# A change to a kernel

A Trainium2 kernel in Tile for eight cores. Each change is traced through the code before it is run; then its result is given, and at the end why.

## The inputs

From the reference program:

~~~python
D_MODEL = 1024
BATCH = 1
SEQ = 1024
DEPTH = 2
HEAD_DIM = 64
ROPE_THETA = 10000.0
EPS = 1e-6
N_MIXERS = 2
DIL_GROUPS = ((128, 1), (512, 4), (2048, 16))
N_DIL_GROUPS = len(DIL_GROUPS)
DIL_HEADS = D_MODEL // HEAD_DIM
DIL_WIDTH = DIL_HEADS * HEAD_DIM
DIL_IN = 3 * N_DIL_GROUPS * DIL_WIDTH + DIL_WIDTH
DIFF_HEADS = D_MODEL // HEAD_DIM // 2
DIFF_QK_DIM = HEAD_DIM
DIFF_V_DIM = 2 * HEAD_DIM
DIFF_WIDTH = DIFF_HEADS * DIFF_V_DIM
DIFF_QK_WIDTH = 2 * DIFF_HEADS * DIFF_QK_DIM
DIFF_IN = 2 * DIFF_QK_WIDTH + 2 * DIFF_WIDTH
Q_BLOCK = 128
N_DIL_LAYERS = (DEPTH + 1) // 2
N_DIFF_LAYERS = DEPTH // 2
kernel_name = "hybrid_dilated_diff_attention_trunk"
_drawn_inputs = setup_float32
def setup_float32(seed: int = 0) -> dict:
    key = jax.random.key(0)
    ks = jax.random.split(key, 12)
    f32 = jnp.float32
    x = jax.random.normal(ks[0], (BATCH, SEQ, D_MODEL), f32)
    norm_pre = 1.0 + 0.05 * jax.random.normal(ks[1], (DEPTH, D_MODEL), f32)
    norm_post = 1.0 + 0.05 * jax.random.normal(ks[2], (DEPTH, D_MODEL), f32)
    dil_w_in = jax.random.normal(ks[3], (N_DIL_LAYERS, D_MODEL, DIL_IN), f32) * D_MODEL ** -0.5
    dil_w_out = jax.random.normal(ks[4], (N_DIL_LAYERS, DIL_WIDTH, D_MODEL), f32) * DIL_WIDTH ** -0.5
    diff_w_in = jax.random.normal(ks[5], (N_DIFF_LAYERS, D_MODEL, DIFF_IN), f32) * D_MODEL ** -0.5
    diff_w_out = jax.random.normal(ks[6], (N_DIFF_LAYERS, DIFF_WIDTH, D_MODEL), f32) * DIFF_WIDTH ** -0.5
    diff_lambda_q1 = 0.1 * jax.random.normal(ks[7], (N_DIFF_LAYERS, DIFF_QK_DIM), f32)
    diff_lambda_k1 = 0.1 * jax.random.normal(ks[8], (N_DIFF_LAYERS, DIFF_QK_DIM), f32)
    diff_lambda_q2 = 0.1 * jax.random.normal(ks[9], (N_DIFF_LAYERS, DIFF_QK_DIM), f32)
    diff_lambda_k2 = 0.1 * jax.random.normal(ks[10], (N_DIFF_LAYERS, DIFF_QK_DIM), f32)
    diff_subln = 1.0 + 0.05 * jax.random.normal(ks[11], (N_DIFF_LAYERS, DIFF_V_DIM), f32)
    return {"x": x, "norm_pre": norm_pre, "norm_post": norm_post,
            "dil_w_in": dil_w_in, "dil_w_out": dil_w_out,
            "diff_w_in": diff_w_in, "diff_w_out": diff_w_out,
            "diff_lambda_q1": diff_lambda_q1, "diff_lambda_k1": diff_lambda_k1,
            "diff_lambda_q2": diff_lambda_q2, "diff_lambda_k2": diff_lambda_k2,
            "diff_subln": diff_subln}
def setup_float32(seed=0):
    import zlib
    import numpy as np
    out = dict(_drawn_inputs(seed))
    spreads = {}
    factors = {'diff_lambda_q2': 23.962,
     'diff_lambda_k2': 46.168,
     'diff_lambda_q1': 8.0,
     'diff_lambda_k1': 8.0}
    for name, (base, spread) in spreads.items():
        noise = np.random.default_rng([zlib.crc32(name.encode()), seed]).standard_normal(out[name].shape)
        drawn = base * np.exp(spread * noise) if base else spread * noise
        out[name] = __import__('jax').numpy.asarray(drawn.astype(out[name].dtype))
    for name, factor in factors.items():
        out[name] = (out[name] * factor).astype(out[name].dtype)
    return out
def setup_inputs():
    return {k: jnp.asarray(v).astype(jnp.bfloat16) for k, v in setup_float32(0).items()}
~~~

## The kernel

This version passes the check below.

~~~python
import heapq
import math
import numpy as np
import ml_dtypes
import concourse.bass as bass
from concourse import mybir
BF = mybir.dt.bfloat16
F32 = mybir.dt.float32
AF = mybir.ActivationFunctionType
ALU = mybir.AluOpType
EPS = 1e-6
GROUPS = [list(range(8))]
LAMBDA_INIT = 0.8 - 0.6 * math.exp(-0.3)
SCALE = 0.125
SQ_MAX = 1.845e19
MS_MAX = 3.4028235e38 / 256.0
def input_shard_spec():
    return {}
def _tables():
    f = 10000.0 ** (-np.arange(0, 64, 2, dtype=np.float32) / 64.0)
    pos = np.arange(1024, dtype=np.float32)
    ang = (f[:, None] * pos[None, :]).astype(np.float32)
    p = np.arange(128)
    cos = np.cos(ang)[p % 32]
    sin = np.sin(ang)[p % 32] * np.where((p % 64) < 32, -1.0, 1.0)[:, None]
    rope = np.stack([cos, sin], 1)
    own = np.zeros((8, 128, 2, 128), np.float32)
    for c in range(8):
        tok = np.concatenate([256 * q + 32 * c + np.arange(32) for q in range(4)])
        own[c] = rope[:, :, tok]
    k = p[:, None]
    q = p[None, :]
    m = np.zeros((128, 4, 128), np.float32)
    m[:, 0] = k <= q
    m[:, 1] = k >= q
    m[:, 2] = (k % 4 == q % 4) & (k // 4 <= q // 4)
    m[:, 3] = k % 4 == q % 4
    ident = np.eye(128, dtype=np.float32)
    swap = np.zeros((128, 128), np.float32)
    swap[p, p ^ 32] = 1.0
    fold = ((k % 32) == (q % 32)).astype(np.float32)
    sel = np.zeros((4, 128), np.float32)
    sel[p // 32, p] = 1.0
    hl = np.zeros((8, 4, 128), np.float32)
    for b in range(4):
        hl[b, b] = hl[4 + b, b] = 1.0
    return rope, own, m, ident, swap, fold, sel, hl
class Net:
    def __init__(self, tc, ins, out):
        self.tc, self.nc, self.ins, self.out = tc, tc.nc, ins, out
        self.now, self.queue, self.seq, self.busy, self.done = 0.0, [], 0, False, set()
    def defer(self, delay, fn, *args):
        self.seq += 1
        heapq.heappush(self.queue, (self.now + delay, self.seq, fn, args))
    def pop(self):
        due, _, fn, args = heapq.heappop(self.queue)
        self.now = max(self.now, due)
        self.busy = True
        fn(*args)
        self.busy = False
    def tick(self, us):
        self.now += us
        if not self.busy:
            while self.queue and self.queue[0][0] <= self.now:
                self.pop()
    def need(self, key):
        assert not self.busy
        while key not in self.done:
            self.pop()
    def flush(self):
        while self.queue:
            self.pop()
    def rstd(self, src_ap, n, tag):
        nc, sm = self.nc, self.small
        v = sm.tile([128, n], F32, tag="rs_v" + tag, bufs=2, name="rs_v")
        self.rstd_ins = nc.vector.tensor_scalar_add(v[:], src_ap, EPS)
        r = sm.tile([128, n], F32, tag="rs_r" + tag, bufs=2, name="rs_r")
        nc.gpsimd.tensor_tensor(r[:], v[:], self.mhalf[:, 0:n], op=ALU.pow)
        return r
    def pt_tile(self, shape, name):
        return self.big.tile(shape, BF, tag="pT", bufs=12, name=name)
    def slot(self, name):
        return self.big.tile([128, 1024], BF, tag="U", bufs=42, name=name)
    def pj(self):
        return self.ps.tile([128, 512], F32, tag="pj", bufs=6, name="pj")
    def pjb(self, shape):
        return self.ps.tile(shape, BF, tag="pj", bufs=6, name="pjb")
    def prologue(self):
        nc, tc, ins = self.nc, self.tc, self.ins
        rope, own, m, ident, swap, fold, sel, hl = _tables()
        b16 = ml_dtypes.bfloat16
        con, big = self.con, self.big
        t = lambda a, n: nc.inline_tensor(np.ascontiguousarray(a), name=n)
        d_rope = t(rope.reshape(128, 2048).astype(b16), "c_rope")
        d_own = t(own.reshape(1024, 256).astype(b16), "c_own")
        d_mask = t(m.reshape(128, 512).astype(b16), "c_mask")
        d_idsw = t(np.concatenate([ident, swap], 1).astype(b16), "c_idsw")
        d_fold = t(fold.astype(np.float32), "c_fold")
        d_sel = t(sel.astype(b16), "c_sel")
        d_hl = t(hl.reshape(8, 512).astype(b16), "c_hl")
        self.x = [None] * 8
        xv = ins["x"][0].rearrange("(t p) d -> p t d", p=128)
        def load_x(tt):
            self.x[tt] = self.slot("x%d" % tt)
            nc.sync.dma_start(self.x[tt][:], xv[:, tt, :])
        load_x(0)
        self.idsw = con.tile([128, 256], BF, name="idsw")
        self.ident, self.swap = self.idsw[:, 0:128], self.idsw[:, 128:256]
        nc.sync.dma_start(self.idsw[:], d_idsw[:])
        load_x(1)
        rows = con.tile([8, 128], BF, name="rows")
        self.hl = con.tile([8, 4, 128], BF, name="hl")
        nc.sync.dma_start(rows[0:8, :], ins["norm_pre"][0].rearrange("(k p) -> k p", p=128))
        pid = nc.sync.partition_id()
        self.w0 = {}
        wv = ins["dil_w_in"][0].rearrange("(k p) c -> p k c", p=128)
        colbase = {"gate": 9216}
        for g in range(3):
            colbase["q%d" % g] = 1024 * g
            colbase["k%d" % g] = 3072 + 1024 * g
            colbase["v%d" % g] = 6144 + 1024 * g
        def load_w0(name):
            w = self.slot("w0" + name)[:].rearrange("p (k c) -> p k c", k=8)
            self.w0[name] = w
            nc.sync.dma_start(w, wv[:, :, bass.ds(pid * 128 + colbase[name], 128)])
        load_x(2)
        load_x(3)
        load_w0("v0")
        nc.sync.dma_start(self.hl[:], d_hl[:].rearrange("k (b e) -> k b e", b=4))
        load_w0("k0")
        self.rope = con.tile([128, 2, 1024], BF, name="rope")
        nc.sync.dma_start(self.rope[:, :, 0:512], d_rope[:].rearrange("p (a t) -> p a t", a=2)[:, :, 0:512])
        load_w0("q0")
        self.mask = con.tile([128, 4, 128], BF, name="mask")
        nc.sync.dma_start(self.mask[:], d_mask[:].rearrange("p (a t) -> p a t", a=4))
        for n in ("v1", "k1", "q1", "v2"):
            load_w0(n)
        load_x(4)
        load_x(5)
        load_w0("k2")
        load_x(6)
        load_w0("q2")
        load_x(7)
        load_w0("gate")
        nc.sync.dma_start(self.rope[:, :, 512:1024], d_rope[:].rearrange("p (a t) -> p a t", a=2)[:, :, 512:1024])
        row1 = con.tile([1, 128], BF, name="row1")
        nc.sync.dma_start(row1[:], ins["diff_subln"][0:1, :])
        self.row1 = row1
        self.own = con.tile([128, 2, 128], BF, name="own")
        nc.sync.dma_start(self.own[:], d_own[bass.ds(pid * 128, 128), :].rearrange("p (a t) -> p a t", a=2))
        self.xr = con.tile([128, 4, 256], BF, name="xr")
        xo = ins["x"][0].rearrange("(q c t) (j e) -> c j t q e", q=4, c=8, t=32, j=4)
        for j in range(4):
            nc.sync.dma_start(self.xr[32 * j:32 * j + 32], xo[bass.ds(pid, 1), j, :, :, :].rearrange("o t q e -> (o t) q e"))
        brow = con.tile([4, 3, 256], BF, name="brow")
        for i, v in enumerate((ins["norm_post"][0], ins["norm_pre"][1], ins["norm_post"][1])):
            nc.sync.dma_start(brow[:, i, :], v.rearrange("(j e) -> j e", j=4))
        sel_t = con.tile([4, 128], BF, name="sel")
        nc.sync.dma_start(sel_t[:], d_sel[:])
        self.fold = con.tile([128, 128], F32, name="fold")
        nc.sync.dma_start(self.fold[:], d_fold[:])
        lrow = con.tile([1, 4, 64], BF, name="lrow")
        for i, n in enumerate(("diff_lambda_q1", "diff_lambda_k1", "diff_lambda_q2", "diff_lambda_k2")):
            nc.sync.dma_start(lrow[:, i, :], ins[n][0:1, :])
        wov = ins["dil_w_out"][0].rearrange("(k p) c -> p k c", p=128)
        self.wo0 = []
        for r in range(8):
            self.wo0.append(self.slot("wo0_%d" % r))
            nc.sync.dma_start(self.wo0[r][:], wov[:, r, :])
        self.ones = con.tile([1, 128], BF, name="ones")
        nc.vector.memset(self.ones[:], 1.0)
        self.mhalf = con.tile([128, 4], F32, name="mhalf")
        nc.gpsimd.memset(self.mhalf[:], -0.5)
        self.one = con.tile([1, 1], F32, name="one")
        nc.vector.memset(self.one[:], 1.0)
        self.ones64 = con.tile([128, 64], BF, name="ones64")
        nc.vector.memset(self.ones64[:], 1.0)
        pt = self.pjb([128, 8])
        nc.tensor.transpose(pt[:], rows[:], self.ident[0:8, 0:8])
        g0 = con.tile([128, 8], BF, name="g0")
        nc.vector.tensor_copy(g0[:], pt[:])
        self.g0 = self.pt_tile([128, 8, 128], "g0x")
        nc.gpsimd.tensor_copy(self.g0[:], g0[:].unsqueeze(2).to_broadcast([128, 8, 128]))
        self.brow, self.sel_t, self.lrow = brow, sel_t, lrow
    def load_l1(self, part):
        nc, ins, big = self.nc, self.ins, self.big
        w1v = ins["diff_w_in"][0].rearrange("(k p) c -> p k c", p=128)
        wo1v = ins["diff_w_out"][0].rearrange("(k p) c -> p k c", p=128)
        for n in part:
            src, base = (wo1v, 0) if n == "o" else (w1v, {"k": 1024, "q": 0, "v": 2048, "g": 3072}[n])
            self.w1[n] = []
            if n in "go":
                half = big.tile([128, 4, 1024], BF, tag="T", bufs=2, name="w1t" + n)
                nc.sync.dma_start(half[:, 0:2, :], src[:, 0:2, base:base + 1024])
                nc.sync.dma_start(half[:, 2:4, :], src[:, 2:4, base:base + 1024])
                self.w1[n] = [half[:, k, :] for k in range(4)]
            for k in range(len(self.w1[n]), 8):
                w = self.slot("w1%s%d" % (n, k))
                nc.sync.dma_start(w[:], src[:, k, base:base + 1024])
                self.w1[n].append(w[:])
    def late_consts(self):
        nc, con = self.nc, self.con
        self.gb = con.tile([128, 3, 256], BF, name="gb")
        for i, w in ((0, 2), (2, 1)):
            p = self.pj()
            nc.tensor.matmul(p[:, 0:256 * w], self.sel_t[:], self.brow[:, i:i + w, :].rearrange("p a e -> p (a e)"), start=True, stop=True)
            nc.scalar.copy(self.gb[:, i:i + w, :].rearrange("p a e -> p (a e)"), p[:, 0:256 * w])
        p = self.pj()
        nc.tensor.matmul(p[:, 0:256], self.ones[:], self.lrow[:].rearrange("p a e -> p (a e)"), start=True, stop=True)
        lv = self.work.tile([128, 4, 64], F32, tag="f2", bufs=2, name="lv")
        nc.vector.tensor_copy(lv[:].rearrange("p a e -> p (a e)"), p[:, 0:256])
        ls = con.tile([128, 2], F32, name="ls")
        lj = self.work.tile([128, 64], F32, tag="ot", bufs=3, name="lj")
        for i in range(2):
            nc.vector.scalar_tensor_tensor(lj[:], lv[:, 2 * i, :], 1.0, lv[:, 2 * i + 1, :], op0=ALU.mult, op1=ALU.mult, accum_out=ls[:, i:i + 1])
        pt = self.pjb([128, 1])
        nc.tensor.transpose(pt[:], self.row1[:], self.ident[0:1, 0:1])
        self.sub = con.tile([128, 1], F32, name="sub")
        nc.vector.tensor_scalar_mul(self.sub[:], pt[:], 0.5 * 0.5 ** 0.5 * (1.0 - LAMBDA_INIT))
        le = con.tile([128, 2], F32, name="le")
        nc.scalar.activation(le[:], ls[:], AF.Exp)
        self.nlam = con.tile([128, 1], F32, name="nlam")
        nc.vector.scalar_tensor_tensor(self.nlam[:], le[:, 1:2], -LAMBDA_INIT, le[:, 0:1], op0=ALU.add, op1=ALU.subtract)
    def norm_x(self, tt):
        nc = self.nc
        h, b = tt // 4, tt % 4
        x = self.x[tt][:]
        junk = self.work.tile([128, 1024], BF, tag="junkx", bufs=1, name="junk")
        ms = self.msx[h][:, b:b + 1]
        nc.scalar.activation(junk[:], x, AF.Square, scale=1.0 / 32.0, accum_out=ms)
    def norm_r(self, h):
        nc, sm = self.nc, self.small
        r = self.rt[h]
        v = sm.tile([128, 4], F32, tag="rxv", bufs=2, name="rxv")
        nc.vector.tensor_scalar_add(v[:], self.msx[h][:], EPS)
        nc.gpsimd.tensor_tensor(r[:, 0:4], v[:], self.mhalf[:, 0:4], op=ALU.pow)
        hl = sm.tile([128, 8], BF, tag="rhl", bufs=2, name="rhl")
        nc.vector.tensor_copy(hl[:, 0:4], r[:, 0:4])
        nc.vector.tensor_tensor(hl[:, 4:8], r[:, 0:4], hl[:, 0:4], op=ALU.subtract)
        def bcast():
            pt = self.pjb([8, 128])
            nc.tensor.transpose(pt[:], hl[:], self.ident)
            rT = sm.tile([8, 128], BF, tag="rT", bufs=2, name="rT")
            nc.vector.tensor_copy(rT[:], pt[:])
            self.tick(0.1)
            self.defer(0.8, spread, rT)
        def spread(rT):
            p = self.pj()
            for b in range(4):
                nc.tensor.matmul(p[:, 128 * b:128 * b + 128], self.hl[:, b, :], rT[:], start=True, stop=True)
            t = self.rope[:, :, 512 * h:512 * h + 512]
            with self.tc.high_priority():
                nc.vector.tensor_tensor(t, t, p[:].unsqueeze(1).to_broadcast([128, 2, 512]), op=ALU.mult)
            self.done.add("spread%d" % h)
            rb = self.rb[h] = self.work.tile([128, 512], F32, tag="rb", bufs=1, name="rb")
            nc.scalar.copy(rb[:], p[:])
            self.tick(0.3)
            self.defer(1.4, perm, rb)
        def perm(rb):
            pp = self.pj()
            for b in range(4):
                nc.tensor.matmul(pp[:, b:b + 1], rb[0:1, :].rearrange("p (i r) -> p r i", r=4)[:, b, :], self.one[:], start=True, stop=True)
            nc.vector.tensor_copy(r[:, 4:8], pp[:, 0:4])
            self.done.add("perm%d" % h)
            self.tick(0.2)
        self.defer(1.9 if h == 0 else 3.0, bcast)
    def fold_g0(self, name, eng):
        w = self.w0[name]
        eng.tensor_tensor(w, w, self.g0[:], op=ALU.mult)
    def norm_xt(self, tt):
        nc = self.nc
        h, b = tt // 4, tt % 4
        pt = self.pjb([128, 8, 128])
        for k in range(8):
            nc.tensor.transpose(pt[:, k, :], self.x[tt][:, 128 * k:128 * k + 128], self.ident)
        dst = self.uT[h][:, :, 128 * b:128 * b + 128]
        if tt in (0, 2, 3, 5, 7):
            nc.vector.tensor_copy(dst, pt[:])
        else:
            nc.scalar.copy(dst, pt[:])
        self.tick(0.53)
    def cols(self, g, ap, b):
        if g == 0:
            return ap[:, 128 * b:128 * b + 128]
        return ap.rearrange("p (i r) -> p r i", r=4)[:, b, :]
    def proj_v(self, h, g, pre=None):
        nc = self.nc
        p = self.pj()
        for b in range(4):
            if pre is not None:
                pre(b)
            for k in range(8):
                nc.tensor.matmul(p[:, 128 * b:128 * b + 128], self.cols(g, self.uT[h][:, k, :], b), self.w0["v%d" % g][:, k, :], start=(k == 0), stop=(k == 7))
            if b < 3:
                self.tick(0.48)
        assert g == 0 or "perm%d" % h in self.done
        r = self.rt[h][:, 0:4] if g == 0 else self.rt[h][:, 4:8]
        nc.vector.tensor_tensor(self.v0[h][g][:], p[:].rearrange("p (b e) -> p b e", b=4), r.unsqueeze(2).to_broadcast([128, 4, 128]), op=ALU.mult)
        self.tick(0.48)
    def rope_apply(self, dst, psum, cos, sin, view, after=None):
        nc = self.nc
        sb = self.work.tile([128, 512], BF, tag="rp_sb", bufs=2, name="rp_sb")
        nc.scalar.copy(sb[:], psum[:])
        t1 = self.work.tile([128, 512], BF, tag="rp_t1", bufs=2, name="rp_t1")
        nc.vector.tensor_tensor(view(t1[:]), view(sb[:]), cos, op=ALU.mult)
        def fin():
            pr = self.pj()
            nc.tensor.matmul(pr[:], self.swap, sb[:], start=True, stop=True)
            t2 = self.work.tile([128, 512], BF, tag="rp_t2", bufs=2, name="rp_t2")
            nc.vector.tensor_tensor(view(t2[:]), view(pr[:]), sin, op=ALU.mult)
            nc.vector.tensor_tensor(dst, t1[:], t2[:], op=ALU.add)
            self.tick(0.22)
            if after is not None:
                after()
        self.defer(1.0, fin)
    def proj_qk(self, h, n, g, after=None):
        nc = self.nc
        p = self.pj()
        for k in range(8):
            nc.tensor.matmul(p[:], self.w0["%s%d" % (n, g)][:, k, :], self.uT[h][:, k, :], start=(k == 0), stop=(k == 7))
            if k % 2 == 1 and k < 7:
                self.tick(0.43)
        assert "spread%d" % h in self.done
        s = slice(512 * h, 512 * h + 512)
        dst = (self.q0 if n == "q" else self.k0)[h][g]
        self.rope_apply(dst, p, self.rope[:, 0, s], self.rope[:, 1, s], lambda a: a, after)
        self.tick(0.43)
    def proj_gate(self, h):
        nc = self.nc
        p = self.pj()
        for k in range(8):
            nc.tensor.matmul(p[:], self.w0["gate"][:, k, :], self.uT[h][:, k, :], start=(k == 0), stop=(k == 7))
            if k % 2 == 1 and k < 7:
                self.tick(0.43)
        t = self.work.tile([128, 512], F32, tag="f2", bufs=2, name="gt0")
        nc.vector.tensor_tensor(t[:], p[:], self.rb[h][:], op=ALU.mult)
        self.sg0[h] = self.silu2(t[:], [128, 512], "sg0")
        self.tick(0.43)
    def silu2(self, p, shape, tag):
        nc = self.nc
        th = self.work.tile([128, 512], BF, tag="th", bufs=2, name="th")
        nc.scalar.activation(th[:], p, AF.Tanh, scale=0.5)
        sg = self.work.tile(shape, BF, tag=tag, bufs=2, name="sg")
        nc.vector.scalar_tensor_tensor(sg[:], th[:], 1.0, p, op0=ALU.add, op1=ALU.mult)
        return sg
    def att0_unit(self, h, g, kind, after=None):
        nc = self.nc
        prev = kind == "prev"
        bs = [b for b in range(4) if not (prev and g == 0 and h == 0 and b == 0)]
        lo = 128 * bs[0]
        sc = [self.pj(), self.pj()]
        def key(b):
            if not prev:
                return h, b
            if g == 0:
                return (h, b - 1) if b else (h - 1, 3)
            return h - 1, b
        for b in bs:
            kh, kb = key(b)
            for hh in range(2):
                r = slice(64 * hh, 64 * hh + 64)
                nc.tensor.matmul(sc[hh][:, 128 * b:128 * b + 128], self.cols(g, self.k0[kh][g][r, :], kb), self.cols(g, self.q0[h][g][r, :], b), start=True, stop=True)
        pT = self.pt_tile([128, 2, 512], "pT")
        for hh in range(2):
            nc.scalar.activation(pT[:, hh, lo:], sc[hh][:, lo:], AF.Exp, scale=SCALE)
        mi = (2 if g == 2 else 0) + (1 if prev else 0)
        for hh in range(2):
            v = pT[:, hh, lo:].rearrange("p (b e) -> p b e", e=128)
            nc.vector.tensor_tensor(v, v, self.mask[:, mi:mi + 1, :].to_broadcast([128, len(bs), 128]), op=ALU.mult)
        first = g == 0 and not prev
        last = g == 2 and (prev or h == 0)
        self.tick(0.55)
        def pv():
            if first:
                self.ov[h] = [self.ps.tile([128, 512], F32, tag="ov", bufs=2, name="ov%d" % i) for i in range(2)]
            num, den = self.ov[h]
            for b in bs:
                kh, kb = key(b)
                for o, lhs in ((num, lambda hh: self.v0[kh][g][:, kb, 64 * hh:64 * hh + 64]), (den, lambda hh: self.ones64[:])):
                    for hh in range(2):
                        nc.tensor.matmul(self.cols(g, o[64 * hh:64 * hh + 64, :], b), lhs(hh), pT[:, hh, 128 * b:128 * b + 128], start=first and b == 0, stop=last and b == 3, tile_position=(0, 64 * hh))
            self.tick(0.55)
            if last:
                self.l0_fin(h)
        self.defer(2.4, pv)
    def l0_att(self, h, g):
        def run():
            self.att0_unit(h, g, "own")
            if g == 0 or h == 1:
                self.defer(1.0, self.att0_unit, h, g, "prev")
        self.defer(1.6, run)
    def l0_fin(self, h):
        with self.tc.high_priority():
            self.l0_fin_(h)
        self.defer(4.7 if h else 14.0, self.mid, h)
    def l0_fin_(self, h):
        nc, tc = self.nc, self.tc
        yt = self.work.tile([128, 512], BF, tag="yt", bufs=1, name="yt")
        den = self.work.tile([128, 512], F32, tag="f2", bufs=2, name="den")
        rc = self.small.tile([128, 16], F32, tag="rc", bufs=2, name="rc")
        rec = self.work.tile([128, 512], F32, tag="f2", bufs=2, name="rec")
        blk = lambda a: a.rearrange("p (c j) -> p c j", j=32)
        num, dn = self.ov[h]
        nc.vector.transpose(den[:], dn[:])
        nc.vector.reciprocal(rc[:], blk(den[:])[:, :, 0])
        nc.vector.transpose(blk(rec[:]), rc[:].unsqueeze(2).to_broadcast([128, 16, 32]))
        nc.vector.scalar_tensor_tensor(yt[:], num[:], 0.5, rec[:], op0=ALU.mult, op1=ALU.mult)
        ys = self.work.tile([128, 8, 64], BF, tag="ys", bufs=1, name="ys")
        tv = lambda a: a.rearrange("w (p s t) -> w p s t", p=2, s=8)
        nc.vector.tensor_tensor(ys[:].rearrange("w s (p t) -> w p s t", p=2), tv(yt[:]), tv(self.sg0[h][:]), op=ALU.mult)
        ya = self.ya[h]
        with tc.collective(replica_groups=GROUPS, shared_outs=[ya[:]], sems=1) as cc:
            inc = cc.remote_dma_broadcast_einops(ya[:], ys[:], remote_sem=cc.sems[0], rearrange="R P S F -> S P R F")
            cc.wait_inc(cc.sems[0], inc, acquire=[ya[:]])
    def mean_sq(self, aps, tag, delay, then, side=None):
        nc, tc = self.nc, self.tc
        n = len(aps)
        ss = self.small.tile([128, n], F32, tag="ss" + tag, bufs=2, name="ss")
        with tc.high_priority():
            for i, a in enumerate(aps):
                junk = self.work.tile([128, 256], BF, tag="junk", bufs=2, name="junkq")
                nc.scalar.activation(junk[:], a, AF.Square, scale=1.0 / 32.0, accum_out=ss[:, i:i + 1])
        def fin():
            with tc.high_priority():
                pf = self.pj()
                nc.tensor.matmul(pf[:, 0:n], self.fold[:], ss[:], start=True, stop=True)
                r = self.rstd(pf[:, 0:n], n, tag)
                if side is not None:
                    with tc.issue_after(self.rstd_ins.ins):
                        side()
                self.tick(0.15)
                then(r)
        self.defer(delay, fin)
    def outproj(self, lhs, wo, po, width):
        nc = self.nc
        for r in range(8):
            for j in range(4):
                nc.tensor.matmul(po[32 * j:32 * j + 32, :], lhs(r), wo[r][:, 256 * j:256 * j + 256], start=(r == 0), stop=(r == 7), tile_position=(0, 32 * j))
    def mid(self, h):
        nc, tc = self.nc, self.tc
        po = self.pj()
        for q in range(2):
            self.outproj(lambda r: self.ya[h][:, r, 32 * q:32 * q + 32], self.wo0, po[:, 256 * q:256 * q + 256], 256)
            self.tick(1.1)
        h1 = self.h1[h]
        g3 = lambda i: self.gb[:, i:i + 1, :].to_broadcast([128, 2, 256])
        u = self.work.tile([128, 2, 256], BF, tag="u1", bufs=1, name="u1")
        pt = {}
        def post(r):
            for q in range(2):
                nc.vector.scalar_tensor_tensor(h1[:, q, :], pg[:, q, :], r[:, q:q + 1], self.xr[:, 2 * h + q, :], op0=ALU.mult, op1=ALU.add)
            hg = self.work.tile([128, 2, 256], F32, tag="f2", bufs=2, name="hg")
            self.mean_sq([h1[:, 0, :], h1[:, 1, :]], "m", 2.6, lambda r: pre(r, hg),
                         side=lambda: nc.vector.tensor_tensor(hg[:], h1[:], g3(1), op=ALU.mult))
            self.done.add("fold2_%d" % h)
        def pre(r, hg):
            nc.vector.tensor_scalar_mul(u[:, 0, :], hg[:, 0, :], r[:, 0:1])
            nc.scalar.mul(u[:, 1, :], hg[:, 1, :], r[:, 1:2])
            self.done.add("fold3_%d" % h)
            self.defer(1.6, trans)
        def trans():
            pt = self.pjb([128, 4, 128])
            for q in range(2):
                for c in range(2):
                    nc.tensor.transpose(pt[:, 2 * q + c, :], u[:, q, 128 * c:128 * c + 128], self.ident)
            with tc.high_priority():
                nc.vector.tensor_copy(self.u1T[h][:], pt[:].rearrange("p (q c) (j t) -> p q c j t", q=2, j=4))
            self.tick(0.3)
            self.done.add("u1T%d" % h)
        pg = self.work.tile([128, 2, 256], F32, tag="f2", bufs=2, name="pg")
        self.mean_sq([po[:, 0:256], po[:, 256:512]], "m", 1.2, post,
                     side=lambda: nc.vector.tensor_tensor(pg[:], po[:].rearrange("p (q e) -> p q e", q=2), g3(0), op=ALU.mult))
    def l1_chunk(self, h, n):
        nc = self.nc
        p = self.pj()
        for m in range(8):
            for k in range(8):
                nc.tensor.matmul(p[:, 64 * m:64 * m + 64], self.w1[n][k][:, 128 * m:128 * m + 128], self.u1T[h][:, :, k % 2, k // 2, :], start=(k == 0), stop=(k == 7))
            if m < 7:
                self.tick(0.27)
        return p
    def l1_proj(self, h, order):
        nc = self.nc
        v3 = lambda a: a.rearrange("p (m t) -> p m t", m=8)
        own = lambda i: self.own[:, i:i + 1, 64 * h:64 * h + 64].to_broadcast([128, 8, 64])
        for n in order:
            p = self.l1_chunk(h, n)
            if n == "g":
                continue
            src = self.work.tile([128, 8, 64], BF, tag="src" + n, bufs=1, name="src" + n)
            flat = src[:].rearrange("p m t -> p (m t)")
            if n == "v":
                nc.scalar.copy(flat, p[:])
                self.l1_send(h, n, src)
            else:
                self.rope_apply(flat, p, own(0), own(1), v3, after=lambda n=n, src=src: self.l1_send(h, n, src))
            self.tick(0.27)
    def l1_send(self, h, n, src):
        tc = self.tc
        dst = {"k": self.kT, "q": self.qT, "v": self.vT}[n][h]
        with tc.collective(replica_groups=GROUPS, shared_outs=[dst[:]], sems=1) as cc:
            inc = cc.remote_dma_broadcast_einops(dst[:], src[:], remote_sem=cc.sems[0], rearrange="R P S (q t) -> S P q R t", sizes={"q": 2})
            cc.wait_inc(cc.sems[0], inc, acquire=[dst[:]])
        self.defer(4.0 if n == "v" else 4.6, self.done.add, n + "T%d" % h)
    def l1_gate(self, h):
        p = self.l1_chunk(h, "g")
        self.sg1[h] = self.silu2(p[:], [128, 512], "sg1")
        self.tick(0.27)
    def tile1(self, ap, b):
        return ap.rearrange("d q r t -> d (q r t)")[:, 128 * b:128 * b + 128]
    def l1_vt(self, h):
        nc = self.nc
        pt = self.pjb([128, 4, 128])
        for b in range(4):
            nc.tensor.transpose(pt[:, b, :], self.tile1(self.vT[h], b), self.ident)
        nc.vector.tensor_copy(self.v1[:, 4 * h:4 * h + 4, 0:128], pt[:])
        self.tick(0.3)
    def l1_scores(self, h, kt):
        nc = self.nc
        b0 = max(0, kt - 4 * h)
        kh, kb = kt // 4, kt % 4
        sc = [self.pj(), self.pj()]
        qv = self.qT[h][:].rearrange("d q r t -> d (q r t)")
        lo = 128 * b0
        for s in range(2):
            r = slice(64 * s, 64 * s + 64)
            nc.tensor.matmul(sc[s][:, lo:], self.tile1(self.kT[kh][r], kb), qv[r, lo:], start=True, stop=True)
        pT = self.pt_tile([128, 2, 512], "p1T")
        lo = 128 * b0
        for s in range(2):
            nc.scalar.activation(pT[:, s, lo:], sc[s][:, lo:], AF.Exp, scale=SCALE)
        if kt >= 4 * h:
            v = pT[:, :, lo:lo + 128]
            nc.vector.tensor_tensor(v, v, self.mask[:, 0:1, :].to_broadcast([128, 2, 128]), op=ALU.mult)
        self.p1[h][kt] = pT
        self.tick(0.3)
    def l1_pv(self, h, b, pTs, pc):
        nc = self.nc
        o = self.ps.tile([128, 2, 256], F32, tag="ov", bufs=2, name="oq")
        n = 4 * h + b + 1
        for s in range(2):
            for kt in range(n):
                nc.tensor.matmul(o[:, s, 0:129], pTs[kt][:, s, 128 * b:128 * b + 128], self.v1[:, kt, 0:129], start=(kt == 0), stop=(kt == n - 1))
        self.tick(0.14 * n)
        sm, wk = self.small, self.work
        with self.tc.high_priority(None if h else 0):
            r = sm.tile([128, 2], F32, tag="r1", bufs=3, name="r1")
            nc.vector.reciprocal(r[:], o[:, :, 128:129].rearrange("p s e -> p (s e)"))
            rl = sm.tile([128, 1], F32, tag="rl", bufs=3, name="rl")
            nc.vector.tensor_tensor(rl[:], r[:, 1:2], self.nlam[:], op=ALU.mult)
            t = wk.tile([128, 128], F32, tag="ot", bufs=3, name="ot")
            nc.scalar.mul(t[:], o[:, 0, 0:128], r[:, 0:1])
            od = wk.tile([128, 128], F32, tag="od", bufs=3, name="od")
            nc.vector.scalar_tensor_tensor(od[:], o[:, 1, 0:128], rl[:], t[:], op0=ALU.mult, op1=ALU.add)
            nc.vector.tensor_scalar(od[:], od[:], SQ_MAX, -SQ_MAX, op0=ALU.min, op1=ALU.max)
            ms = sm.tile([128, 1], F32, tag="oms", bufs=3, name="oms")
            junk = wk.tile([128, 128], BF, tag="junk", bufs=2, name="junko")
            nc.scalar.activation(junk[:], od[:], AF.Square, scale=1.0 / 16.0, accum_out=ms[:])
        self.defer(1.6, self.l1_nrm, h, pc, od, ms)
    def l1_nrm(self, h, pc, od, ms):
        nc, sm, wk = self.nc, self.small, self.work
        with self.tc.high_priority(None if h else 0):
            r0 = sm.tile([128, 1], F32, tag="or0", bufs=3, name="or0")
            v = sm.tile([128, 1], F32, tag="orv", bufs=3, name="orv")
            nc.vector.tensor_scalar_add(v[:], ms[:], 0.5 * EPS)
            nc.gpsimd.tensor_tensor(r0[:], v[:], self.mhalf[:, 0:1], op=ALU.pow)
            lt = sm.tile([128, 1], F32, tag="olt", bufs=3, name="olt")
            nc.vector.tensor_scalar(lt[:], ms[:], MS_MAX, None, op0=ALU.is_lt)
            ob = wk.tile([128, 128], BF, tag="ob", bufs=3, name="ob")
            nc.vector.tensor_scalar(ob[:], od[:], r0[:], lt[:], op0=ALU.mult, op1=ALU.mult)
        self.obs[pc].append(ob)
        if len(self.obs[pc]) == 2:
            self.defer(1.1, self.exchange, h, pc)
    def piece(self, h, b):
        self.l1_pv(h, b, self.p1[h], 2 * h + b // 2)
    def exchange(self, h, pc):
        nc, tc = self.nc, self.tc
        with tc.high_priority(None if h else 0):
            pt = self.pjb([128, 2, 128])
            for i in range(2):
                nc.tensor.transpose(pt[:, i, :], self.obs[pc][i][:], self.ident)
            ysrc = self.work.tile([128, 8, 32], BF, tag="ys1", bufs=2, name="ys1")
            nc.vector.tensor_scalar_mul(ysrc[:].rearrange("p s t -> p (s t)"), pt[:].rearrange("p a e -> p (a e)"), self.sub[:])
            y3 = self.y3[pc]
            with tc.collective(replica_groups=GROUPS, shared_outs=[y3[:]], sems=1) as cc:
                inc = cc.remote_dma_broadcast_einops(y3[:], ysrc[:], remote_sem=cc.sems[0], rearrange="R P S F -> S P R F")
                cc.wait_inc(cc.sems[0], inc, acquire=[y3[:]])
        self.tick(0.15)
        if h == 1:
            self.defer(2.4, self.piece_out, h, pc % 2)
        else:
            self.done.add("y3%d" % pc)
    def piece_out(self, h, q):
        nc, tc = self.nc, self.tc
        pc = 2 * h + q
        yg = self.work.tile([128, 8, 32], BF, tag="yg", bufs=2, name="yg")
        nc.vector.tensor_tensor(yg[:], self.y3[pc][:], self.sg1[h][:].rearrange("p (m t) -> p m t", m=8)[:, :, 32 * q:32 * q + 32], op=ALU.mult)
        po = self.pj()
        self.outproj(lambda r: yg[:, r, :], self.w1["o"], po[:, 0:256], 256)
        self.tick(0.9)
        f = self.work.tile([128, 256], F32, tag="fin", bufs=1, name="fin")
        def fin(r):
            fo = self.work.tile([128, 256], BF, tag="fo", bufs=2, name="fo")
            nc.vector.scalar_tensor_tensor(fo[:], f[:], r[:], self.h1[h][:, q, :], op0=ALU.mult, op1=ALU.add)
            gt = self.big.tile([128, 8, 256], BF, tag="gt", bufs=2, name="gt")[:]
            with tc.collective(replica_groups=GROUPS, shared_outs=[gt], sems=1) as cc:
                inc = cc.remote_dma_broadcast_einops(gt, fo[:], remote_sem=cc.sems[0], repeat="R P F -> S P R F")
                cc.wait_inc(cc.sems[0], inc, acquire=[gt])
            ov = self.out[0].rearrange("(q r t) (j e) -> q j t r e", q=4, r=8, j=4)
            for j in range(4):
                nc.sync.dma_start(ov[pc, j], gt[32 * j:32 * j + 32])
        self.mean_sq([po[:, 0:256]], "p", 0.8, fin, side=lambda: nc.vector.tensor_tensor(f[:], po[:, 0:256], self.gb[:, 2, :], op=ALU.mult))
    def run(self):
        tc, nc = self.tc, self.nc
        with tc.sbuf_pool(name="con", bufs=1) as con, tc.sbuf_pool(name="big", bufs=1) as big, \
                tc.sbuf_pool(name="work", bufs=2) as work, tc.sbuf_pool(name="small", bufs=4) as small, \
                tc.psum_pool(name="ps", bufs=1) as ps:
            self.con, self.big, self.work, self.small, self.ps = con, big, work, small, ps
            self.prologue()
            H = range(2)
            self.uT = [big.tile([128, 8, 512], BF, tag="T", bufs=2, name="uT%d" % h) for h in H]
            self.w1, self.rb = {}, [None, None]
            self.msx = [con.tile([128, 4], F32, name="msx%d" % h) for h in H]
            self.rt = [con.tile([128, 8], F32, name="rt%d" % h) for h in H]
            self.qk0 = [[self.pt_tile([128, 2, 512], "qk%d_%d" % (h, g)) for g in range(3)] for h in H]
            self.k0 = [[t[:, 0, :] for t in r] for r in self.qk0]
            self.q0 = [[t[:, 1, :] for t in r] for r in self.qk0]
            self.v0 = [[con.tile([128, 4, 128], BF, name="v%d_%d" % (h, g)) for g in range(3)] for h in H]
            self.ya = [big.tile([128, 8, 64], BF, name="ya%d" % h) for h in H]
            self.h1 = [big.tile([128, 2, 256], F32, name="h1%d" % h) for h in H]
            self.u1T = [big.tile([128, 2, 2, 4, 32], BF, name="u1T%d" % h) for h in H]
            self.kT = [big.tile([128, 2, 8, 32], BF, name="kT%d" % h) for h in H]
            self.qT = [big.tile([128, 2, 8, 32], BF, name="qT%d" % h) for h in H]
            self.vT = [big.tile([128, 2, 8, 32], BF, name="vT%d" % h) for h in H]
            self.v1 = big.tile([128, 8, 130], BF, name="v1")
            self.y3 = [big.tile([128, 8, 32], BF, name="y3%d" % i) for i in range(4)]
            self.obs = [[] for _ in range(4)]
            self.sg1, self.sg0, self.ov, self.p1 = [None, None], [None, None], [None, None], [{}, {}]
            nc.vector.memset(self.v1[:, :, 128:130], 1.0)
            with tc.manual_schedule(engines={mybir.EngineType.PE, mybir.EngineType.Pool}):
                self.program()
    def program(self):
        nc = self.nc
        for tt in range(4):
            self.norm_x(tt)
            self.norm_xt(tt)
            if tt == 1:
                self.fold_g0("v0", nc.vector)
        self.fold_g0("k0", nc.vector)
        self.fold_g0("q0", nc.vector)
        self.norm_r(0)
        for n in ("v1", "k1", "q1", "v2", "k2", "q2", "gate"):
            self.fold_g0(n, nc.gpsimd if n in ("q1", "k2", "gate") else nc.vector)
        for h in range(2):
            for g in range(3):
                self.proj_v(h, g)
                self.proj_qk(h, "k", g)
                self.proj_qk(h, "q", g, after=lambda h=h, g=g: self.l0_att(h, g))
                if h == 0 and g > 0:
                    for tt in (2 * g + 2, 2 * g + 3):
                        self.norm_x(tt)
                        self.defer(3.0 + (tt % 2), self.norm_xt, tt)
                    if g == 2:
                        self.norm_r(1)
            self.proj_gate(h)
            if h == 0:
                self.late_consts()
                self.load_l1("kqvgo")
        self.need("u1T0")
        self.l1_proj(0, "vkq")
        self.need("fold2_1")
        self.l1_gate(0)
        self.need("fold3_1")
        self.l1_scores(0, 0)
        self.l1_vt(0)
        self.l1_scores(0, 1)
        self.need("u1T1")
        self.l1_proj(1, "q")
        self.l1_scores(0, 2)
        self.l1_proj(1, "k")
        self.l1_scores(0, 3)
        for b in range(4):
            self.piece(0, b)
        self.l1_proj(1, "v")
        for kt in range(8):
            self.defer(0.9 * kt if kt < 5 else 1.8 + 0.55 * kt, self.l1_scores, 1, kt)
        self.defer(3.0, self.l1_vt, 1)
        for b, t in enumerate((5.6, 6.2, 7.0, 7.6)):
            self.defer(t, self.piece, 1, b)
        self.defer(0.5, self.piece_out, 0, 0)
        self.defer(1.6, self.piece_out, 0, 1)
        self.l1_gate(1)
        self.flush()
def kernel(tc, ins, outs):
    Net(tc, ins, outs[0]).run()
~~~

## The check

Each version is built for the chip and then run in the instruction-level simulator with its race detector on. The run must end, and the outputs must be finite and agree with the reference within bounds. A version can fail by a data race, a semaphore race, a deadlock, NaN or inf, wrong values, a read of memory that it has not written, or a refusal by the build. The simulator fills memory that was never written with NaN and refuses most reads of bytes that still belong to an earlier tile. Tile gives a tile its slot at its first write; tiles of one tag take their slots in the order in which the code first writes them, while other ready work may be reordered; a deadlock over slots is found when the kernel is built.

## Change 1, to the kernel above

~~~diff
--- before.py
+++ after.py
@@ -637,7 +637,7 @@
             self.obs = [[] for _ in range(4)]
             self.sg1, self.sg0, self.ov, self.p1 = [None, None], [None, None], [None, None], [{}, {}]
             nc.vector.memset(self.v1[:, :, 128:130], 1.0)
-            with tc.manual_schedule(engines={mybir.EngineType.PE, mybir.EngineType.Pool}):
+            with tc.manual_schedule(engines={mybir.EngineType.PE, mybir.EngineType.Pool, mybir.EngineType.DVE}):
                 self.program()
     def program(self):
         nc = self.nc
~~~

### Trace

1. The diff has one hunk. In `run`, the set given to `tc.manual_schedule` grows from `{PE, Pool}` to `{PE, Pool, DVE}` around `self.program()`. No tile, shape, tag, bank, semaphore or operand is edited; the issue order of every `nc.vector` instruction traced inside `program()` is what changes.

2. What the order means. PE and Pool were already held to traced order, and the `defer`/`tick` queue produces that order. DVE was free, so a ready `nc.vector` instruction could pass one that was blocked on a slot. Now it cannot. A slot is taken at a tile's first write, so the question for each tag is: in traced order, are more tiles live than `bufs` when a DVE write needs a slot whose last reader is a later DVE instruction?

3. Tag `f2`, 2 slots: `lv`, `gt0`, `den`, `rec`, `pg`, `hg`. `pg` is written by `side()` and read by `then(r)` in the same `fin` call; since `busy` is set, `self.tick(0.15)` pops nothing. `hg` is likewise read by `pre` inside the same call. `gt0`, `lv` and `den`/`rec` are consumed where they are made. At most two are live, so this tag closes.

4. Tags `rp_sb` and `rp_t1`, 2 slots: written in `rope_apply`, last read in `fin`, 1.0 later. The next `rope_apply` follows at least 0.43 + 3*0.43 = 1.72 later in layer 0, or 0.27 + 7*0.27 = 2.16 in layer 1. The earlier `fin` is therefore popped first. `fin`, `th`, `yt` and `rs_v`/`rs_r` are used within one call.

5. Tag `rb`, 1 slot, has its last DVE reader in `proj_gate`, directly after the k = 7 matmul with no tick between. Fixing DVE adds no gap between that matmul and its read.

6. Tag `od`, 3 slots: `od = wk.tile([128, 128], F32, tag="od", bufs=3, name="od")`. The first write is the DVE `scalar_tensor_tensor(od[:], ...)` in `l1_pv`. The last read is DVE `nc.vector.tensor_scalar(ob[:], od[:], r0[:], lt[:], ...)` in `l1_nrm`, queued by `self.defer(1.6, self.l1_nrm, h, pc, od, ms)`. `for b in range(4): self.piece(0, b)` makes four. Does the first `l1_nrm` come before the fourth `od`?

7. Times, with t at the `rope_apply` of `l1_proj(1, "k")`; its `fin` is due at t+1.00. The end of that projection ticks 0.27, and `l1_scores(0, 3)` ticks 0.30, giving t+0.57. `l1_pv` ticks 0.14*n before its DVE work.
   - b=0, n=1: t+0.71. od0 is written and its `l1_nrm` is due at t+2.31.
   - b=1, n=2: t+0.99. od1 is written; the rope `fin` is not yet due.
   - b=2, n=3: t+1.41. The rope `fin` pops and ticks 0.22, giving t+1.63. Its `l1_send` queues only `done.add`. od2 is written.
   - b=3, n=4: t+2.19, below 2.31. od3 is written before any `l1_nrm` is traced.

8. Could something else pop and push the clock by 0.12? `need("u1T1")` has drained `mid(1)` through `trans`, and u1T0 was needed earlier. The q rope `fin` popped during the k chunk's ticks. What remains from `l1_send` is `done.add`, which does not tick. `piece_out` and the h = 1 scores are deferred only after `l1_proj(1, "v")`. Nothing printed closes the 0.12.

9. Follow it on the machine. DVE order is od0 work, od1 work, od2 work, then r, rl and the first write of od3, and only after those the `l1_nrm` instructions. od3 needs the slot of od0, the oldest of three. od0 still has its read by `ob`, behind od3 in the same fixed queue. od3 waits for that read, and that read cannot pass od3. All three slots have the same pending reader type, so no other slot is free either.

10. In the earlier version the `l1_nrm` work of od0 depended only on ACT's `ms` and Pool's pow, both available, so free DVE scheduling could issue it ahead of od3. `tc.high_priority(None if h else 0)` does not remove the tile's release condition.

11. Data hazards: Tile still tracks the same accesses, so no unordered pair is introduced. `issue_after(self.rstd_ins.ins)` adds edges from an earlier DVE instruction to later ones, which agree with traced order.

12. Weighing: step 9 is a closed wait cycle, fixed by traced order alone and independent of schedule, found while slots are assigned at build. The forecast is a deadlock over the `od` slots, resting on the 2.19 against 2.31 count.

Verdict before the run: it deadlocks (chance of passing: 5 in 100).

### Result

The version deadlocked.

~~~text
concourse.bass_interp.DeadlockException: Deadlock detected!
Tile od_2046 (needed by I-2047, InstTensorScalarPtr from kernel.py::554) is waiting for a slot of tag 'od' (without tag= or offset=, a tile's tag is its name) of pool 'work' (bufs=3); all of that tag's slots are held by od_1980, od_1997, od_2025.
If the tiles on a line above must be live at the same time, raise bufs= for their tag or give some of them another tag.
Core 0, ins I-2048, InstTensorScalarPtr from kernel.py::555 deadlocked waiting for instruction I-2047, InstTensorScalarPtr from kernel.py::554 to complete in instruction I-2048
Core 0, ins I-2051, InstActivation from kernel.py::558 deadlocked waiting for instruction I-2048, InstTensorScalarPtr from kernel.py::555 to complete in instruction I-2051
Core 0, ins I-2063, InstTensorScalarPtr from kernel.py::565 deadlocked waiting for instruction I-2048, InstTensorScalarPtr from kernel.py::555 to start in instruction I-2063
Core 0, ins I-2064, InstTensorTensor from kernel.py::566 deadlocked waiting for instruction I-2063, InstTensorScalarPtr from kernel.py::565 to complete in instruction I-2064
Core 0, ins I-2066, InstTensorScalarPtr from kernel.py::568 deadlocked waiting for instruction I-2063, InstTensorScalarPtr from kernel.py::565 to start in instruction I-2066
Core 0, ins I-2068, InstTensorScalarPtr from kernel.py::570 deadlocked waiting for instruction I-2064, InstTensorTensor from kernel.py::566 to complete in instruction I-2068
Core 0, ins I-2068, InstTensorScalarPtr from kernel.py::570 deadlocked waiting for instruction I-2066, InstTensorScalarPtr from kernel.py::568 to complete in instruction I-2068
Core 0, ins I-2079, InstTensorScalarPtr from kernel.py::565 deadlocked waiting for instruction I-2068, InstTensorScalarPtr from kernel.py::570 to start in instruction I-2079
Core 0, ins I-2079, InstTensorScalarPtr from kernel.py::565 deadlocked waiting for instruction I-2063, InstTensorScalarPtr from kernel.py::565 to start in instruction I-2079
[cut]
~~~

## Trying a fix

Steps 7 and 9 found this: `od_2046` is od3, and `od_1980`, `od_1997` and `od_2025` are od0 to od2. The h = 1 pieces repeat it: piece 3 is due at 7.6, `l1_nrm` at 7.9 or later. Four slots are needed; two suffice for `ot`, which pays the space.

~~~diff
--- before.py
+++ after.py
@@ -211,5 +211,5 @@
         nc.vector.tensor_copy(lv[:].rearrange("p a e -> p (a e)"), p[:, 0:256])
         ls = con.tile([128, 2], F32, name="ls")
-        lj = self.work.tile([128, 64], F32, tag="ot", bufs=3, name="lj")
+        lj = self.work.tile([128, 64], F32, tag="ot", bufs=2, name="lj")
         for i in range(2):
             nc.vector.scalar_tensor_tensor(lj[:], lv[:, 2 * i, :], 1.0, lv[:, 2 * i + 1, :], op0=ALU.mult, op1=ALU.mult, accum_out=ls[:, i:i + 1])
@@ -549,7 +549,7 @@
             rl = sm.tile([128, 1], F32, tag="rl", bufs=3, name="rl")
             nc.vector.tensor_tensor(rl[:], r[:, 1:2], self.nlam[:], op=ALU.mult)
-            t = wk.tile([128, 128], F32, tag="ot", bufs=3, name="ot")
+            t = wk.tile([128, 128], F32, tag="ot", bufs=2, name="ot")
             nc.scalar.mul(t[:], o[:, 0, 0:128], r[:, 0:1])
-            od = wk.tile([128, 128], F32, tag="od", bufs=3, name="od")
+            od = wk.tile([128, 128], F32, tag="od", bufs=4, name="od")
             nc.vector.scalar_tensor_tensor(od[:], o[:, 1, 0:128], rl[:], t[:], op0=ALU.mult, op1=ALU.add)
             nc.vector.tensor_scalar(od[:], od[:], SQ_MAX, -SQ_MAX, op0=ALU.min, op1=ALU.max)
~~~

Both halves trace four `od` writes before the first `l1_nrm`, and the h = 0 tiles are read before h = 1 begins, so four slots suffice. The 512 bytes come from `ot`, whose reads directly follow its writes. A fourth `oms` waits only on DVE reads that do not need it. In h = 0 the fourth `ob` waits for transposes that need only ob0 and ob1. A later hidden cycle is the remaining risk. Chance of passing: 85 in 100.

The patched version passed the check.

The run confirms that the fault is gone and that no later slot cycle stops the build; the patched version was not run on a chip. The patch cures the fault and keeps DVE in the manual schedule. It gives up one `ot` buffer, so each new `ot` tile waits for the last use of the `ot` tile two before it. No run tested the `od` hunk alone, so it is not proven that the space from the `ot` hunks is needed.

## Why change 1 failed

The rule, from the printed slot rule and the message, is that, when all of a tag's slots are held, their releasing readers may not all stand behind the waiter on a queue held in traced order. The kernel before the change has the same `od` lines and the same three slots. There DVE order was free, so a ready `l1_nrm` could go ahead of the blocked write.

On a chip. The build stops while the instructions are being ordered, so no program exists and nothing reaches a chip.

The trace in hindsight. The forecast before the first run was right. Steps 7 and 9 decided it and hold. The result settles the doubt of step 8 about a missing 0.12: three older `od` tiles held every slot when the fourth was needed, so nothing moved an `l1_nrm` ahead. It also bears out step 2, since I-2063 waits only for I-2048 "to start", which is a queue order and no data dependence. The trace stopped at h = 0; the h = 1 pieces also need four `od` slots. The patched version passed, so no further deadlock was hidden behind this one.

To carry over. When an engine is put under a manual schedule, take each first write on that engine, and each first write elsewhere that an instruction of that engine waits for, and count, with the new tile, the earlier tiles of its tag whose releasing use stands later than that write or instruction in the traced order of that engine or waits for work that does. Use the deferral times for the order, and compare the count with `bufs`.
